# A change to a kernel

A Trainium2 kernel in raw Bass. Each change is traced through the code before it is run; then its result is given, and at the end why.

## The inputs

From the reference program:

~~~python
D_MODEL = 1024
BATCH = 1
SEQ = 256
DEPTH = 2
HGRN_HEADS = 4
HGRN_HEAD_DIM = 128
HGRN_WIDTH = HGRN_HEADS * HGRN_HEAD_DIM
HGRN_CHUNK = 64
SB_HEADS = 8
SB_HEAD_DIM = 64
SB_WIDTH = SB_HEADS * SB_HEAD_DIM
SB_BLOCK = 128
FFN_DIM = 3584
N_EXPERTS = 8
TOP_K = 2
RMS_EPS = 1e-6
IN_WIDTH = 4 * HGRN_WIDTH + 3 * SB_WIDTH + 2 * D_MODEL
GRID_W = 64
CTX_LEN = 256
HEAD_DIM = 64
MIX_WIDTH = D_MODEL
GROUP_WIDTH = MIX_WIDTH // 2
N_Q_HEADS = GROUP_WIDTH // HEAD_DIM
N_KV_HEADS = N_Q_HEADS // 4
KV_WIDTH = N_KV_HEADS * HEAD_DIM
HYENA_WIDTH = GROUP_WIDTH
HYENA_ORDER = 2
HYENA_SHORT_CONV = 3
HYENA_EMB = 33
HYENA_HIDDEN = 64
HYENA_DECAY_TARGET = 1e-2
HYENA_SHORT_DECAY_PCT = 0.3
HYENA_LONG_DECAY_PCT = 1.5
Q_BLOCK = 128
WINDOW = 128
NA_ROWS = 8
NA_COLS = 16
ROPE_THETA = 10000.0
EPS = 1e-6
NEG_INF = -1e30
N_EVEN = (DEPTH + 1) // 2
N_ODD = DEPTH // 2
EVEN_SPLITS = (GROUP_WIDTH, KV_WIDTH, KV_WIDTH, (HYENA_ORDER + 1) * HYENA_WIDTH, GROUP_WIDTH, HYENA_WIDTH)
def setup_inputs(seed=0):
    out = dict(first_inputs(seed))
    for name, value in second_inputs(seed + 1).items():
        if name != "x":
            out[name + "_2"] = value
    return out
def setup_inputs(seed=0):
    import zlib
    import numpy as np
    out = dict(_drawn_inputs(seed))
    spreads = {}
    factors = {'hgrn_lb_logits': 2.962,
     'hgrn_out_norm': 2.982,
     'glob_q_norm_2': 8.0,
     'glob_k_norm_2': 8.0,
     'hy_conv_b_2': 2.693,
     'win_q_norm_2': 8.0,
     'win_k_norm_2': 8.0,
     'win_sink_2': 8.0,
     'nat_q_norm_2': 8.0,
     'nat_k_norm_2': 8.0,
     'nat_rpb_2': 38.292}
    for name, (base, spread) in spreads.items():
        noise = np.random.default_rng([zlib.crc32(name.encode()), seed]).standard_normal(out[name].shape)
        drawn = base * np.exp(spread * noise) if base else spread * noise
        out[name] = jnp.asarray(drawn.astype(out[name].dtype))
    for name, factor in factors.items():
        out[name] = (out[name] * factor).astype(out[name].dtype)
    return out
~~~

## The kernel

This version passes the check below. Parts that the changes do not touch are left out, as marked.

~~~python
from contextlib import ExitStack
import numpy as np
# ... lines 3 to 8 stand in the diff
ALU = mybir.AluOpType
AX = mybir.AxisListType
P = 128
D = 1024
KD = D // P
S = 256
F = 3584
# ... lines 16 to 21 stand in the diff
IN1 = 22
IN2 = 13
ADA = 12
OUTP = 4
FSTEP = F // 256
FFN = 3 * FSTEP
LAYER1 = IN1 + OUTP + OUTP
BLOCK1 = LAYER1 + FFN + LAYER1 + E * FFN
# ... lines 30 to 33 left out
C_Q, C_K, C_V, C_HU, C_G, C_HG = 0, 4, 5, 6, 18, 22
# ... lines 35 to 43 left out
def constants():
# ... lines 45 to 48 left out
    c[:, K_1024:K_1024 + P] = 1.0 / D
# ... lines 50 to 90 left out
def two_blocks(nc, panels, x_in, ctx_in, consts_in, small_in, dft_in, decay_in, pos_in, w1_in, w2_in, w3_in,
               skip_in, rpb_in, out):
    stack = ExitStack()
    with stack:
        def sb(name, words, parts=P, dt=F32):
            return stack.enter_context(nc.sbuf_tensor(name, [parts, words], dt))
        sems = {}
        def sem(name):
            if name not in sems:
                sems[name] = stack.enter_context(nc.semaphore(name))
            return sems[name]
        seen = {}
        def nth(eng, name, k=1):
            key = (eng.engine, name)
            seen[key] = seen.get(key, 0) + k
            return seen[key]
# ... lines 107 to 115 stand in the diff
        rstd = sb("rstd", 512)
        ada = sb("ada", 48)
        ada_a = sb("ada_a", 16)
        cond = sb("cond", 16)
        lbs = sb("lbs", 32)
        stat = sb("stat", 16)
# ... lines 122 to 127 stand in the diff
        c3 = cT[:, :].rearrange("p (k n) -> p k n", k=KD)
        ones1 = cst[:, K_ONE:K_ONE + 1]
        eps1 = cst[:, K_EPS:K_EPS + 1]
        def K(at, n=P):
            return cst[:, at:at + n]
        def bank(b, n=1):
            return ps[:, b:b + n, :].rearrange("p b n -> p (b n)")
        def slot(p, a, b):
            s = p % RING
            return ring[:, s * PW + a:s * PW + b]
# ... lines 138 to 142 left out
        def attention_units(layer):
            us = []
            def gqa(c, half, qt, stream, kind):
                r = slice(half * 64, half * 64 + 64)
                first = 0 if stream == 0 else 2
                us.append(dict(
# ... lines 149 to 151 left out
                    v=lambda n: proj[:, C_V * 512 + (first + n) * P + half * 64:][:, 0:64],
# ... lines 153 to 155 left out
                    y=yT[r, c * 512 + stream * S + qt * P:][:, 0:P]))
            def neighbour(h, qt):
                half, c = h % 2, h // 2
                r = slice(half * 64, half * 64 + 64)
                us.append(dict(
# ... lines 161 to 165 left out
                    y=yT[r, (4 + c) * 512 + qt * P:][:, 0:P]))
# ... lines 167 to 183 left out
        def probs(i):
            return arena[:, 6144 + (i % 3) * 520:][:, 0:520]
        def probsT(i):
# ... lines 187 to 202 stand in the diff
                sp.dma_start(ring[:, s * PW:(s + 1) * PW], panels[bass.ds(p, 1), :, :].rearrange("a p n -> p (a n)")) \
                  .then_inc(LANDED[s], 16)
            sp.dma_start(xT[:, :], x_in).then_inc(sem("inputs_landed"), 16)
            sp.dma_start(sml[:, :], small_in).then_inc(sem("inputs_landed"), 16)
            sp.dma_start(cst[:, :], consts_in).then_inc(sem("inputs_landed"), 16)
            for s in range(RING):
                load(s, s)
            sp.dma_start(cT[:, :], ctx_in).then_inc(sem("context_landed"), 16)
            full = PANELS // RING
            with sp.Fori(1, full) as r:
                for s in range(RING):
                    sp.wait_ge(DONE, r * RING + (s - RING + 1))
                    load(r * RING + s, s)
            for p in range(full * RING, PANELS):
                sp.wait_ge(DONE, p - RING + 1)
                load(p, p % RING)
        @block.tensor
        def _(pe):
            at = [0]
            def mm(o, w, m, start, stop, skip=False):
                return nc.tensor.matmul(o, w, m, start=start, stop=stop, skip_group_check=skip)
            def landed(p, rounds=0):
                pe.wait_ge(LANDED[p % RING], 16 * (p // RING + 1) + rounds * 16)
            def take():
                p = at[0]
                at[0] += 1
                landed(p)
                return p
            def panel_T(p, b, n, rhs):
                for m in range(2):
                    o = bank(b)[:, m * 256:m * 256 + n] if n <= 256 else bank(b + m)
                    for k in range(KD):
                        last = mm(o, slot(p, k * 256 + m * P, k * 256 + (m + 1) * P), rhs(k), k == 0, k == KD - 1)
                return last
            def norm(streams=1):
                pe.wait_ge(sem("squares_ready"), nth(pe, "squares_ready"))
                for s in range(streams):
                    for k in range(KD):
                        last = mm(bank(0)[:, s * S:(s + 1) * S], K(K_1024), h3[:, k, s * S:(s + 1) * S],
                                  k == 0, k == KD - 1)
                last.then_inc(sem("mean_square_ready"), 1)
            def project1():
                pe.wait_ge(sem("h_ready"), nth(pe, "h_ready", KD))
                for p in range(IN1):
# ... lines 247 to 250 left out
                    if p < 18:
                        last = panel_T(q, p % 8, S, lambda k: h3[:, k, 0:S])
                    else:
                        for tb in range(2):
                            for k in range(KD):
                                last = mm(bank(p % 8)[:, tb * S:(tb + 1) * S], h3[:, k, tb * P:(tb + 1) * P],
                                          slot(q, k * 256, (k + 1) * 256), k == 0, k == KD - 1)
                    last.then_inc(DONE, 1)
# ... lines 259 to 299 left out
            def stick():
                pe.wait_ge(sem("hgrn_done"), nth(pe, "hgrn_done"))
                for g in range(2):
                    L = arena[:, g * 3072:g * 3072 + 1536]
                    W = arena[:, g * 3072 + 1536:(g + 1) * 3072]
# ... lines 305 to 323 left out
                    for i in range(4):
# ... lines 325 to 327 left out
                        w = W[:, i * 384:(i + 1) * 384]
# ... lines 329 to 331 left out
            def mix_out():
                pe.wait_ge(sem("o_a_ready"), nth(pe, "o_a_ready"))
                pe.wait_ge(sem("o_b_ready"), nth(pe, "o_b_ready", 2))
                for j in range(2):
                    for br in range(2):
                        q = take()
                        for m in range(4):
                            o = bank(4 * j + 2 * br + m // 2)[:, (m % 2) * S:(m % 2 + 1) * S]
                            for k in range(4):
                                last = mm(o, slot(q, k * 512 + m * P, k * 512 + (m + 1) * P),
                                          y3[:, 4 * br + k, 0:S], k == 0, k == 3)
                        last.then_inc(DONE, 1)
                pe.wait_ge(sem("mixed_ready"), nth(pe, "mixed_ready", 2))
                for j in range(OUTP):
                    panel_T(take(), j, S, lambda k: h3[:, k, 0:S]).then_inc(DONE, 1)
            def ffn(p0, e=0):
                hb = [arena[:, 1024:1536], arena[:, 1536:2048]]
                def up(p, f, r):
                    for j in range(2):
                        landed(p + j, r)
                        panel_T(p + j, 2 * j + f % 2, S, lambda k: h3[:, k, 0:S]).then_inc(DONE, 1)
                def down(p, f, r, count):
                    landed(p, r)
                    pe.wait_ge(sem("hidden_ready"), count)
                    for k in range(2):
                        for m in range(KD):
                            last = mm(bank(4 + m // 2)[:, (m % 2) * S:(m % 2 + 1) * S],
# ... lines 359 to 365 stand in the diff
                for b in range(4):
# ... lines 367 to 378 stand in the diff
                    for k in range(KD):
                        last = mm(bank(1)[:, tb * 8:tb * 8 + 8], h3[:, k, tb * P:(tb + 1) * P],
                                  sml[:, S_ROUT + k * 8:S_ROUT + k * 8 + 8], k == 0, k == KD - 1)
                last.then_inc(sem("logits_ready"), 1)
                for j in range(4):
# ... lines 384 to 386 left out
                    for c in range(4):
                        last = nc.tensor.transpose(bank(j)[:, c * P:(c + 1) * P],
                                                   h3[:, half * 4 + c, tb * P:(tb + 1) * P], K(K_ID))
# ... lines 390 to 405 left out
                last.then_inc(sem("slot_weights_ready"), 1)
# ... lines 407 to 409 left out
            def scatter(e, count):
                for j in range(4):
                    if j >= 2:
                        pe.wait_ge(sem("rows_added"), count + (j - 1))
                    for m in range(2):
                        c = 2 * j + m
                        last = mm(bank(6 + j % 2)[:, m * S:(m + 1) * S], yS[:, c * P:(c + 1) * P],
                                  G[:, bass.ds(e * S, S)], True, True)
# ... lines 418 to 444 stand in the diff
                        for tb in range(2):
                            last = mm(bank(2 + half)[:, c * P:(c + 1) * P],
                                      hN[:, tb * D + (half * 4 + c) * P:][:, 0:P],
                                      SEL[:, bass.ds(e * S + tb * P, P)], tb == 0, tb == 1)
# ... lines 449 to 476 stand in the diff
                project1()
                hgrn()
                stick()
                mix_out()
# ... lines 481 to 489 stand in the diff
                    many = pe.value_load(crowded[0:1, 0:1], min_val=0, max_val=1)
                    with pe.If(many == 1):
                        with pe.Fori(0, E) as e:
                            ffn(at[0], e)
                    with pe.Else():
                        with pe.Fori(0, E) as e:
                            compact_expert(at[0], e)
                        pe.wait_ge(sem("rows_copied"), E + 1)
                        scatter(E, 4 * E)
                    at[0] += E * FFN
            norm()
            def hyena_filters():
                h1 = proj[0:64, 2304:2560]
                h2 = proj[0:64, 2560:2816]
                pe.wait_ge(sem("filter_tables_landed"), nth(pe, "filter_tables_landed", 16 * 7))
# ... lines 505 to 531 left out
            def adaln():
                if at[0] == BLOCK1:
# ... lines 534 to 536 left out
                for p in range(ADA):
                    q = take()
                    for k in range(KD):
                        last = mm(bank(1 + p // 2)[0:2, (p % 2) * 256:(p % 2 + 1) * 256], cond[:, 2 * k:2 * k + 2],
                                  slot(q, k * 256, (k + 1) * 256), k == 0, k == KD - 1)
                    last.then_inc(DONE, 1)
# ... lines 543 to 547 left out
            def project2(layer):
                pe.wait_ge(sem("h_mod_ready"), nth(pe, "h_mod_ready", 2 * KD))
                for p in range(IN2):
# ... lines 551 to 556 left out
                    if layer == 1 and p in (7, 8):
                        for tb in range(4):
                            for k in range(KD):
                                last = mm(bank(b, 2)[:, tb * S:(tb + 1) * S], h3[:, k, tb * P:(tb + 1) * P],
                                          slot(q, k * 256, (k + 1) * 256), k == 0, k == KD - 1)
                    elif p == 2:
                        for k in range(KD):
                            mm(bank(b), slot(q, k * 256, k * 256 + P), h3[:, k, :], k == 0, k == KD - 1)
                        for tb in range(4):
                            for k in range(KD):
                                last = mm(bank(b + 1)[:, tb * P:(tb + 1) * P], h3[:, k, tb * P:(tb + 1) * P],
                                          slot(q, k * 256 + P, (k + 1) * 256), k == 0, k == KD - 1)
                    else:
                        for m in range(2):
                            for k in range(KD):
                                last = mm(bank(b + m)[:, 0:n], slot(q, k * 256 + m * P, k * 256 + (m + 1) * P),
                                          h3[:, k, 0:n], k == 0, k == KD - 1)
                    last.then_inc(DONE, 1)
# ... lines 575 to 673 left out
            def out2(layer):
                n = 512 if layer == 0 else S
                pe.wait_ge(sem("y2_ready"), nth(pe, "y2_ready"))
                for j in range(OUTP):
# ... lines 678 to 682 left out
                    last.then_inc(DONE, 1)
# ... lines 684 to 695 left out
        def _(act):
# ... lines 697 to 701 left out
            def f(o, i, fn, **kw):
                return nc.scalar.activation(o, i, fn, **kw)
            panel = [0]
            def multiplied(k):
                panel[0] += k
                act.wait_ge(DONE, panel[0])
            def norm(first=False, streams=1):
                if first:
# ... lines 710 to 712 left out
                if streams == 2:
                    act.wait_ge(sem("context_landed"), 16)
                    step(f(h3[:, :, 0:S], x3, ACT.Square))
                    f(h3[:, :, S:512], c3, ACT.Square).then_inc(sem("squares_ready"), 1)
                else:
                    f(h3[:, :, 0:S], x3, ACT.Square).then_inc(sem("squares_ready"), 1)
# ... lines 719 to 721 left out
            def project1():
                for p in range(0, IN1, 2):
                    multiplied(1)
                    o = proj[:, p * 512:(p + 1) * 512]
                    f(o, bank(p % 8), ACT.Copy, scale=0.125 if p * 2 in (SQ, SQ + 2) else 1.0) \
                        .then_inc(sem("proj_even_copied"), 1)
                    panel[0] += 1
            def hgrn(layer):
# ... lines 730 to 734 left out
                step(f(q, proj[:, HQ * S:(HQ + 4) * S], ACT.Silu))
                f(proj[:, HOG * S:(HOG + 4) * S], proj[:, HOG * S:(HOG + 4) * S], ACT.Silu) \
# ... lines 737 to 757 left out
                f(arena[:, 8192:8704], bank(4), ACT.Copy).then_inc(sem("cross_copied"), 1)
# ... lines 759 to 763 left out
            def stick():
                for g in range(2):
                    L = arena[:, g * 3072:g * 3072 + 1536]
                    W = arena[:, g * 3072 + 1536:(g + 1) * 3072]
# ... lines 768 to 772 left out
                    f(W, W, ACT.Exp).then_inc(sem("stick_exp_ready"), 1)
                    act.wait_ge(sem("stick_o_ready"), nth(act, "stick_o_ready"))
                    for c in range(2):
                        ins = f(y3[:, 4 + 2 * g + c, 0:S], bank(4 + g)[:, c * S:(c + 1) * S], ACT.Copy)
# ... lines 777 to 779 left out
            def ffn(p0, e=0):
                sg = [arena[:, 0:512], arena[:, 512:1024]]
                def silu(p, f_, more):
                    act.wait_ge(DONE, more + (p + 1))
                    f(sg[f_ % 2], bank(f_ % 2), ACT.Silu).then_inc(sem("gate_silu_ready"), 1)
                silu(p0, 0, e * FFN)
                with act.Fori(0, FSTEP // 2 - 1) as i:
# ... lines 787 to 812 stand in the diff
                norm(first=layer == 0)
                project1()
                hgrn(layer)
                stick()
# ... lines 817 to 823 stand in the diff
                    for tb in range(2):
                        ins = f(rt[:, 16 + 8 * tb:24 + 8 * tb], rt[:, 8 * tb:8 * tb + 8], ACT.Exp,
                                bias=rt[:, 34 + tb:35 + tb])
# ... lines 827 to 839 stand in the diff
                    f(G[:, S:], bank(4, 4), ACT.Copy).then_inc(sem("slot_weights_copied"), 1)
                    act.wait_ge(sem("crowded_ready"), nth(act, "crowded_ready"))
                    many = act.value_load(crowded[0:1, 0:1], min_val=0, max_val=1)
                    with act.If(many == 1):
                        with act.Fori(0, E) as e:
                            ffn(panel[0], e)
                    with act.Else():
                        with act.Fori(0, E) as e:
                            compact_expert(panel[0], e)
# ... lines 849 to 854 stand in the diff
                for _ in range(2):
                    act.wait_ge(sem("filter_phase_ready"), nth(act, "filter_phase_ready"))
                    src = proj[0:64, 2944:3200]
                    dst = proj[0:64, 2304:2560] if _ == 0 else proj[0:64, 2560:2816]
                    f(dst, src, ACT.Sin).then_inc(sem("filter_hidden_ready"), 1)
# ... lines 860 to 864 left out
            def project2(layer):
                for p in range(IN2):
# ... lines 867 to 874 left out
                    f(o, i, ACT.Copy).then_inc(sem("pair_copied"), 1)
            def qk_norm(layer):
# ... lines 877 to 893 left out
                f(gates, gates, ACT.Silu).then_inc(sem("y_gates_ready"), 1)
            def hyena():
                nat = proj[:, (C_HU + 4) * 512:(C_HU + 12) * 512]
                for j in range(8):
                    act.wait_ge(sem("natural_ready"), nth(act, "natural_ready"))
                    f(nat[:, j * 512:(j + 1) * 512], bank(j % 2), ACT.Copy).then_inc(sem("natural_copied"), 1)
            def attend(layer):
                us = attention_units(layer)
                n = len(us)
                def turned_copy(j):
# ... lines 904 to 907 left out
                    f(probsT(j)[:, 0:kk], bank(2 + j % 2)[:, 0:kk], ACT.Copy).then_inc(sem("probsT_ready"), 1)
                for i in range(n + 2):
                    if i < n:
# ... lines 911 to 914 left out
                        if u["kind"] != "plain":
# ... lines 916 to 918 left out
                            f(scores_sb(i)[:, S:512], bank(6 + i % 2)[:, 0:S], ACT.Copy, scale=0.125) \
# ... lines 920 to 939 left out
            for layer in range(2):
                panel[0] += ADA
                if layer == 1:
                    act.wait_ge(sem("y2_ready"), nth(act, "y2_ready"))
                    for h in range(8):
                        for r in range(4):
                            src = bass.AP(rpb_in.tensor, h * 465 + (7 - r) * 31 + 15 - 63, [[1, 64], [31, 4], [1, 64]])
                            dst = arena[(r % 2) * 64:(r % 2) * 64 + 64, (h * 2 + r // 2) * S:(h * 2 + r // 2 + 1) * S]
                            act.dma_start(dst.rearrange("p (a b) -> p a b", a=4), src) \
                               .then_inc(sem("position_bias_landed"), 16)
                act.wait_ge(DONE, panel[0])
                f(arena[0:2, 6144:9216], ps[0:2, 1:7, :].rearrange("p b n -> p (b n)"), ACT.Copy) \
# ... lines 952 to 963 left out
        def _(pool):
            pool.memset(zrow[:, :], 0.0).then_inc(sem("accumulators_free"), 1)
# ... lines 966 to 978 left out
            for o in range(2):
# ... lines 980 to 986 left out
                pool.tensor_tensor(hm, a[:, :, 0, :], a[:, :, 1, :], ALU.subtract).then_inc(sem("taps_combined"), 1)
        @block.vector
        def _(dve):
# ... lines 990 to 995 left out
            panel = [0]
            def multiplied(k):
                panel[0] += k
                dve.wait_ge(DONE, panel[0])
            def signal(ins, name):
                ins.then_inc(sem(name), 1)
                made[name] = made.get(name, 0) + 1
                dve.wait_ge(sem(name), made[name])
            made = {}
# ... lines 1005 to 1026 left out
            def hgrn(layer):
# ... lines 1028 to 1042 left out
                if layer == 0:
                    signal(V.tensor_tensor(e0, lf, z, ALU.subtract), "key_exponent_ready")
                else:
                    step(V.scalar_tensor_tensor(lbs[:, 8:12], lbs[:, 0:4], 0.0, lbs[:, 4:8], ALU.min, ALU.subtract))
                    step(V.tensor_tensor(lbs[:, 12:16], lbs[:, 8:12], lbs[:, 0:4], ALU.subtract))
                    rest = lbs[:, 12:16].unsqueeze(2).to_broadcast([P, 4, S])
                    step(V.tensor_tensor(e0, lf, z, ALU.subtract))
                    signal(V.tensor_tensor(heads(e0), heads(e0), rest, ALU.add), "key_exponent_ready")
                    less = lbs[:, 0:4].unsqueeze(2).to_broadcast([P, 4, S])
                    step(V.tensor_tensor(heads(lf), heads(lf), less, ALU.subtract))
# ... lines 1053 to 1073 left out
                for lv in range(8):
# ... lines 1075 to 1078 left out
                    signal(V.tensor_tensor(v(E[lv % 2]), v(b), v(b)[:, :, B - 1:B].to_broadcast([P, 512 // B, 2 * B]),
                                           ALU.subtract), "level_exponent_ready")
# ... lines 1081 to 1106 left out
            def stick():
                strict = K(K_STRICT).unsqueeze(1).to_broadcast([P, 4, P])
                for g in range(2):
                    L = arena[:, g * 3072:g * 3072 + 1536]
                    W = arena[:, g * 3072 + 1536:(g + 1) * 3072]
# ... lines 1112 to 1119 left out
                    signal(V.tensor_scalar(v(W), z, 0.0, None, ALU.min), "stick_exponent_ready")
                    dve.wait_ge(sem("stick_exp_ready"), nth(dve, "stick_exp_ready"))
                    step(V.tensor_tensor(v(W)[:, :, 0:P], v(W)[:, :, 0:P], strict, ALU.mult))
                    signal(V.tensor_tensor(v(W)[:, :, S:384], v(W)[:, :, S:384], strict, ALU.mult),
                           "stick_weights_ready")
            def mix_out():
                dve.wait_ge(sem("gates_ready"), nth(dve, "gates_ready"))
                for j in range(2):
# ... lines 1128 to 1133 left out
                    signal(V.tensor_tensor(h3[:, 4 * j:4 * j + 4, 0:S], v(ga), v(gb), ALU.add), "mixed_ready")
# ... lines 1135 to 1142 left out
            def ffn(p0, e=0):
                sg = [arena[:, 0:512], arena[:, 512:1024]]
                hb = [arena[:, 1024:1536], arena[:, 1536:2048]]
                def gated(p, f, more, count):
# ... lines 1147 to 1160 stand in the diff
                project1()
                hgrn(layer)
                stick()
# ... lines 1164 to 1172 stand in the diff
                        if j < 3:
                            step(ins)
                        else:
                            signal(ins, "x_done")
                    made["accumulators_free"] = 1
                    announce("accumulators_free")
# ... lines 1179 to 1184 left out
            for tb in range(2):
# ... lines 1186 to 1188 left out
                more = rt[:, 64:128].rearrange("p (a b) -> p a b", a=8)
                tie = rt[:, 128:192].rearrange("p (a b) -> p a b", a=8)
                low = K(K_LOW, 64).rearrange("p (a b) -> p a b", a=8)
                step(V.tensor_tensor(more, other, own, ALU.is_gt))
                step(V.tensor_tensor(tie, other, own, ALU.is_equal))
                step(V.tensor_tensor(tie, tie, low, ALU.mult))
                step(V.tensor_tensor(more, more, tie, ALU.add))
                step(V.tensor_reduce(rt[:, 40 + 8 * tb:48 + 8 * tb], more, AX.X, ALU.add))
# ... lines 1197 to 1225 left out
            for tb in range(2):
                step(V.tensor_tensor(sel4[:, :, tb, :], K(K_IOTA).unsqueeze(1).to_broadcast([P, 8, P]),
                                     place[:, 8 * tb:8 * tb + 8].unsqueeze(2).to_broadcast([P, 8, P]), ALU.is_equal))
# ... lines 1229 to 1253 stand in the diff
                    o = xT[:, j * 512:(j + 1) * 512]
                    V.tensor_tensor(o, o, bank(6 + j % 2), ALU.add).then_inc(sem("rows_added"), 1)
                dve.wait_ge(sem("rows_added"), count + 4)
            def dense_expert(e):
                ffn(panel[0], e)
# ... lines 1259 to 1264 left out
                announce("accumulators_free")
# ... lines 1266 to 1268 left out
            with dve.If(many == 1):
                with dve.Fori(0, E) as e:
                    dense_expert(e)
            with dve.Else():
                with dve.Fori(0, E) as e:
                    compact_expert(panel[0], e)
                add_rows(4 * E)
            panel[0] += E * FFN
# ... lines 1277 to 1279 left out
            def hyena_filters():
                dve.wait_ge(sem("filter_tables_landed"), nth(dve, "filter_tables_landed", 16 * 7))
                arg = proj[0:64, 2944:3200]
                turn = proj[0:64, 3200:3456]
                for n in range(2):
# ... lines 1285 to 1287 left out
                    step(V.tensor_scalar(turn, arg, 1.0 / (2 * PI), None, ALU.mult))
                    step(V.tensor_scalar(turn, turn, 12582912.0, None, ALU.add))
                    step(V.tensor_scalar(turn, turn, 12582912.0, None, ALU.subtract))
                    for part in (6.28125, 0.0019350051879882812, 3.019916050561733e-07):
                        step(V.scalar_tensor_tensor(arg, turn, -part, arg, ALU.mult, ALU.add))
# ... lines 1293 to 1312 left out
            def modulate(layer):
                dve.wait_ge(sem("context_landed"), 16)
                panel[0] += ADA
# ... lines 1316 to 1326 left out
                for k in range(KD):
                    for s, src in enumerate((x3, c3)):
                        o = h3[:, k, s * S:(s + 1) * S]
                        step(V.scalar_tensor_tensor(o, src[:, k, :], ada_a[:, 2 * k + s:2 * k + s + 1],
# ... lines 1331 to 1349 left out
            def hyena():
                dve.wait_ge(sem("y_gates_ready"), nth(dve, "y_gates_ready"))
                for j in range(12):
                    src = proj[:, (C_HU + j) * 512:(C_HU + j + 1) * 512].rearrange("p (s t) -> p s t", s=2)
                    dst = hT[:, j * 512:(j + 1) * 512] if j < 8 else proj[:, (C_HU + j - 8) * 512:(C_HU + j - 7) * 512]
# ... lines 1355 to 1464 left out
def kernel(**inputs):
# ... lines 1466 to 1469 left out
    at = 0
# ... lines 1471 to 1530 left out
    arrays = dict(
        panels=panels, x=tokens(a["x"]), ctx=tokens(a["ctx_2"]), consts=constants(), small=small, dft=dft_tables(),
        decay=decay_table(), position=position_table(), w1=a["hy_w1_2"][0], w2=a["hy_w2_2"][0], w3=a["hy_w3_2"][0],
        skip=a["hy_skip_2"].reshape(1024), rpb=a["nat_rpb_2"][0, :, :, ::-1].reshape(-1))
# ... lines 1535 to 1541 left out
~~~

## The check

Each version is built for the chip and then run in the instruction-level simulator with its race detector on. The run must end, and the outputs must be finite and agree with the reference within bounds. A version can fail by a data race, a semaphore race, a deadlock, NaN or inf, wrong values, a read of memory that it has not written, or a refusal by the build. The simulator fills memory that was never written with NaN and refuses most reads of bytes that still belong to an earlier tile. The race detector takes semaphore waits and drains, with what follows from them, as order. Queue order serves between TensorE's matmuls and transposes, except in the row-tile case below; on another engine it does not order a compute instruction's write after an earlier compute instruction's read, whatever the distance. It also counts as data races, when nothing orders them, two engines on one PSUM bank and 32-partition quadrant, reads included; two matmuls from different row tiles of one tiling mode into one bank and quadrant; and two Pool instructions in which different Q7 cores both read or both write the same 16 partitions, the cores being counted from each operand's start partition. A wait on an engine's compute instruction covers its earlier compute instructions. Most reads of SBUF or PSUM bytes last written under another tensor's name are refused, padding included.

## Change 1, to the kernel above

~~~diff
--- before.py
+++ after.py
@@ -3,6 +3,7 @@
 import concourse.bass as bass
 from concourse import mybir
 F32 = mybir.dt.float32
+F32R = mybir.dt.float32r
 BF16 = mybir.dt.bfloat16
 I32 = mybir.dt.int32
 ACT = mybir.ActivationFunctionType
@@ -16,6 +17,7 @@
 E = 8
 PW = 2048
 RING = 6
+SPLIT = 3
 EPS = 1e-6
 PI = float(np.pi)
 SLOTS = 128
@@ -107,9 +109,13 @@
         ring = sb("ring", RING * PW)
         xT = sb("xT", KD * S)
         cT = sb("cT", KD * S)
+        at_hT = nc.sbuf_base
         hT = sb("hT", KD * 512)
+        at_proj = nc.sbuf_base
         proj = sb("proj", 26 * 512)
+        at_yT = nc.sbuf_base
         yT = sb("yT", KD * 512)
+        at_arena = nc.sbuf_base
         arena = sb("arena", 9728)
         cst = sb("cst", K_N)
         sml = sb("sml", S_N)
@@ -122,6 +128,16 @@
         rt = sb("rt", 400)
         zrow = sb("zrow", 640, dt=BF16)
         ps = stack.enter_context(nc.psum_tensor("ps", [P, 8, 512], F32))
+        def over(name, at, first, words):
+            return nc.alloc_sbuf_tensor_at(name, [P, words], F32R, offset=at + 4 * first)
+        W_high = over("W_high", at_proj, 0, SPLIT * PW)
+        W_low = over("W_low", at_proj, SPLIT * PW, SPLIT * PW)
+        h_high = over("h_high", at_yT, 0, KD * S)
+        h_low = over("h_low", at_yT, KD * S, KD * S)
+        xe_high = over("xe_high", at_hT, 0, KD * P)
+        xe_low = over("xe_low", at_hT, KD * P, KD * P)
+        hid_high = over("hid_high", at_arena, 2048, 1024)
+        hid_low = over("hid_low", at_arena, 3072, 1024)
         h3 = hT[:, :].rearrange("p (k n) -> p k n", k=KD)
         y3 = yT[:, :].rearrange("p (k n) -> p k n", k=KD)
         x3 = xT[:, :].rearrange("p (k n) -> p k n", k=KD)
@@ -187,16 +203,18 @@
             return arena[:, 7704 + (i % 2) * 512:][:, 0:512]
         def scores_sb(i):
             return arena[:, 4096 + (i % 2) * 520:4096 + (i % 2) * 520 + 520]
-        hN = proj[:, 4096:6144]
-        xeT = proj[:, 6144:7168]
-        yS = proj[:, 7168:8192]
-        G = proj[:, 9216:11520]
+        hN = yT[:, 0:2048]
+        yS = yT[:, 2048:3072]
+        G = arena[:, 6144:8448]
         SEL = arena[:, 4096:6144]
         SELW = arena[:, 6144:8192]
         crowded = stack.enter_context(nc.sbuf_tensor("crowded", [1, 1], I32))
         block = stack.enter_context(nc.Block())
         LANDED = [sem(f"panel_landed_{s}") for s in range(RING)]
         DONE = sem("panels_multiplied")
+        def split(t, p, a, b):
+            s = p % SPLIT
+            return t[:, s * PW + a:s * PW + b]
         @block.sync
         def _(sp):
             def load(p, s):
@@ -359,7 +377,6 @@
                                       slot(p, k * D + m * P, k * D + (m + 1) * P),
                                       hb[f % 2][:, k * S:(k + 1) * S], False, True, True)
                     last.then_inc(DONE, 1)
-                h0 = hid[0]
                 er = e * (FFN // RING)
                 up(p0, 0, er)
                 pe.wait_ge(sem("accumulators_free"), e + accs[0])
@@ -367,12 +384,54 @@
                     mm(bank(4 + b), zrow[:, 0:P], zrow[:, P:640], True, False, True)
                 with pe.Fori(0, FSTEP // 2 - 1) as i:
                     up(p0 + 2, 1, er + i)
-                    down(p0 + 4, 0, er + i, e * FSTEP + i * 2 + (h0 + 1))
+                    down(p0 + 4, 0, er + i, e * FSTEP + i * 2 + 1)
                     up(p0 + 5, 0, er + i)
-                    down(p0 + 7, 1, er + i, e * FSTEP + i * 2 + (h0 + 2))
+                    down(p0 + 7, 1, er + i, e * FSTEP + i * 2 + 2)
                 up(p0 + 38, 1, er)
-                down(p0 + 40, 0, er, e * FSTEP + (h0 + FSTEP - 1))
-                down(p0 + 41, 1, er, e * FSTEP + (h0 + FSTEP))
+                down(p0 + 40, 0, er, e * FSTEP + (FSTEP - 1))
+                down(p0 + 41, 1, er, e * FSTEP + FSTEP)
+            def mm3(o, w, m, start, stop, skip=False):
+                mm(o, w[0], m[0], start, False, skip)
+                mm(o, w[0], m[1], False, False, skip)
+                return mm(o, w[1], m[0], False, stop, skip)
+            def W(p, a, b):
+                return split(W_high, p, a, b), split(W_low, p, a, b)
+            def dense_layer(p0):
+                def up(p, b, count):
+                    pe.wait_ge(sem("panel_split"), count)
+                    for m in range(2):
+                        for k in range(KD):
+                            last = mm3(bank(b)[:, m * S:(m + 1) * S], W(p, k * 256 + m * P, k * 256 + (m + 1) * P),
+                                       (h_high[:, k * S:(k + 1) * S], h_low[:, k * S:(k + 1) * S]),
+                                       k == 0, k == KD - 1)
+                    last.then_inc(DONE, 1)
+                def down(p, f, count, hidden):
+                    pe.wait_ge(sem("panel_split"), count)
+                    pe.wait_ge(sem("hidden_split"), hidden)
+                    for k in range(2):
+                        a = (f % 2) * 512 + k * S
+                        for m in range(KD):
+                            last = mm3(bank(4 + m // 2)[:, (m % 2) * S:(m % 2 + 1) * S],
+                                       W(p, k * D + m * P, k * D + (m + 1) * P),
+                                       (hid_high[:, a:a + S], hid_low[:, a:a + S]), False, True, True)
+                    last.then_inc(DONE, 1)
+                pe.wait_ge(sem("h_split"), nth(pe, "h_split", KD))
+                up(p0, 0, 1)
+                up(p0 + 1, 2, 2)
+                pe.wait_ge(sem("accumulators_free"), 1)
+                for b in range(4):
+                    mm(bank(4 + b), zrow[:, 0:P], zrow[:, P:640], True, False, True)
+                with pe.Fori(0, FSTEP // 2 - 1) as i:
+                    up(p0 + 2, 1, i * 6 + 3)
+                    up(p0 + 3, 3, i * 6 + 4)
+                    down(p0 + 4, 0, i * 6 + 5, i * 2 + 1)
+                    up(p0 + 5, 0, i * 6 + 6)
+                    up(p0 + 6, 2, i * 6 + 7)
+                    down(p0 + 7, 1, i * 6 + 8, i * 2 + 2)
+                up(p0 + 38, 1, 39)
+                up(p0 + 39, 3, 40)
+                down(p0 + 40, 0, 41, FSTEP - 1)
+                down(p0 + 41, 1, 42, FSTEP)
             def router():
                 pe.wait_ge(sem("h_ready"), nth(pe, "h_ready", KD))
                 for tb in range(2):
@@ -418,27 +477,28 @@
                     last.then_inc(sem("rows_spread"), 1)
             def compact_expert(p0, e):
                 hd = [arena[:, 1024:1280], arena[:, 1536:1792]]
-                hT2 = [arena[:, 1280:1536], arena[:, 1792:2048]]
-                er = e * (FFN // RING)
-                def up(p, b, r):
-                    landed(p, r)
+                e1 = e * FFN + FFN
+                f1 = e * FSTEP + FSTEP
+                def up(p, b, count):
+                    pe.wait_ge(sem("panel_split"), count)
                     for k in range(KD):
-                        last = mm(bank(b)[:, 0:S], xeT[:, k * P:(k + 1) * P], slot(p, k * 256, (k + 1) * 256),
-                                  k == 0, k == KD - 1)
+                        last = mm3(bank(b)[:, 0:S], (xe_high[:, k * P:(k + 1) * P], xe_low[:, k * P:(k + 1) * P]),
+                                   W(p, k * 256, (k + 1) * 256), k == 0, k == KD - 1)
                     last.then_inc(DONE, 1)
                 def turn(f, count):
-                    pe.wait_ge(sem("c_hidden_ready"), count)
+                    pe.wait_ge(sem("hidden_made"), count)
                     for k in range(2):
                         last = nc.tensor.transpose(bank(6)[:, k * P:(k + 1) * P], hd[f % 2][:, k * P:(k + 1) * P],
                                                    K(K_ID))
-                    last.then_inc(sem("c_hidden_turned"), 1)
-                def down(p, f, r, count):
-                    landed(p, r)
-                    pe.wait_ge(sem("c_hidden_copied"), count)
+                    last.then_inc(sem("hidden_turned"), 1)
+                def down(p, f, count, hidden):
+                    pe.wait_ge(sem("panel_split"), count)
+                    pe.wait_ge(sem("hidden_split"), hidden)
                     for k in range(2):
+                        a = (f % 2) * 512 + k * P
                         for n in range(2):
-                            last = mm(bank(4 + n), hT2[f % 2][:, k * P:(k + 1) * P],
-                                      slot(p, k * D + n * 512, k * D + (n + 1) * 512), False, True, True)
+                            last = mm3(bank(4 + n), (hid_high[:, a:a + P], hid_low[:, a:a + P]),
+                                       W(p, k * D + n * 512, k * D + (n + 1) * 512), False, True, True)
                     last.then_inc(DONE, 1)
                 for half in range(2):
                     for c in range(4):
@@ -449,28 +509,29 @@
                 last.then_inc(sem("tokens_gathered"), 1)
                 pe.wait_ge(sem("rows_copied"), e + 1)
                 scatter(e, e * 4)
-                pe.wait_ge(sem("tokens_copied"), e * 2 + 2)
-                up(p0, 0, er)
+                pe.wait_ge(sem("tokens_split"), e + 1)
+                up(p0, 0, e1 + 1)
                 for b in range(2):
                     mm(bank(4 + b), zrow[:, 0:P], zrow[:, P:640], True, False, True)
                 pe.wait_ge(sem("rows_added"), e * 4 + 4)
-                up(p0 + 1, 2, er)
+                up(p0 + 1, 2, e1 + 2)
                 with pe.Fori(0, FSTEP // 2 - 1) as i:
-                    up(p0 + 2, 1, er + i)
-                    turn(0, e * FSTEP + i * 2 + 1)
-                    up(p0 + 3, 3, er + i)
-                    down(p0 + 4, 0, er + i, e * FSTEP + i * 2 + 1)
-                    up(p0 + 5, 0, er + i)
-                    turn(1, e * FSTEP + i * 2 + 2)
-                    up(p0 + 6, 2, er + i)
-                    down(p0 + 7, 1, er + i, e * FSTEP + i * 2 + 2)
-                up(p0 + 38, 1, er)
-                turn(0, e * FSTEP + (FSTEP - 1))
-                up(p0 + 39, 3, er)
-                down(p0 + 40, 0, er, e * FSTEP + (FSTEP - 1))
-                turn(1, e * FSTEP + FSTEP)
-                down(p0 + 41, 1, er, e * FSTEP + FSTEP)
-            hid, accs = [0], [1]
+                    s, h = e1 + i * 6, f1 + i * 2
+                    up(p0 + 2, 1, s + 3)
+                    turn(0, h + 1)
+                    up(p0 + 3, 3, s + 4)
+                    down(p0 + 4, 0, s + 5, h + 1)
+                    up(p0 + 5, 0, s + 6)
+                    turn(1, h + 2)
+                    up(p0 + 6, 2, s + 7)
+                    down(p0 + 7, 1, s + 8, h + 2)
+                up(p0 + 38, 1, e1 + 39)
+                turn(0, f1 + (FSTEP - 1))
+                up(p0 + 39, 3, e1 + 40)
+                down(p0 + 40, 0, e1 + 41, f1 + (FSTEP - 1))
+                turn(1, f1 + FSTEP)
+                down(p0 + 41, 1, e1 + 42, f1 + FSTEP)
+            accs = [1]
             pe.wait_ge(sem("inputs_landed"), 48)
             for layer in range(2):
                 norm()
@@ -481,9 +542,8 @@
                 norm()
                 if layer == 0:
                     pe.wait_ge(sem("h_ready"), nth(pe, "h_ready", KD))
-                    ffn(at[0])
+                    dense_layer(at[0])
                     at[0] += FFN
-                    hid[0] += FSTEP
                     accs[0] += 2
                 else:
                     router()
@@ -787,26 +847,48 @@
                     silu(p0 + 2, 1, e * FFN + i * 6)
                     silu(p0 + 5, 0, e * FFN + i * 6)
                 silu(p0 + 38, 1, e * FFN)
-            def compact_expert(p0, e):
-                sg = [arena[:, 0:256], arena[:, 512:768]]
-                hT2 = [arena[:, 1280:1536], arena[:, 1792:2048]]
+            def high_part(p, before, rounds):
+                act.wait_ge(LANDED[p % RING], rounds * 16 + 16 * (p // RING + 1))
+                act.wait_ge(DONE, before + (p - 2))
+                f(split(W_high, p, 0, PW), ring[:, (p % RING) * PW:(p % RING + 1) * PW], ACT.Copy) \
+                    .then_inc(sem("panel_high"), 1)
+            def silu_and_high(p0, e, before, n, src, made):
+                sg = [arena[:, 0:n], arena[:, 512:512 + n]]
+                eF, eR = e * FFN, e * (FFN // RING)
                 def silu(p, f_, more):
                     act.wait_ge(DONE, more + (p + 1))
-                    f(sg[f_ % 2], bank(f_ % 2)[:, 0:S], ACT.Silu).then_inc(sem("c_gate_silu_ready"), 1)
-                def copy(f_, count):
-                    act.wait_ge(sem("c_hidden_turned"), count)
-                    f(hT2[f_ % 2], bank(6)[:, 0:S], ACT.Copy).then_inc(sem("c_hidden_copied"), 1)
+                    f(sg[f_ % 2], bank(f_ % 2)[:, 0:n], ACT.Silu).then_inc(sem("gate_activated"), 1)
+                def hidden(f_, count):
+                    act.wait_ge(sem(made), count)
+                    a = (f_ % 2) * 512
+                    f(hid_high[:, a:a + n], src(f_), ACT.Copy).then_inc(sem("hidden_high"), 1)
+                silu(p0, 0, eF)
+                for p in range(2, 5):
+                    high_part(p0 + p, eF, eR)
+                with act.Fori(0, FSTEP // 2 - 1) as i:
+                    for j in range(1, 3):
+                        silu(p0 + 3 * j - 1, j, eF + i * 6)
+                        hidden(j - 1, before + i * 2 + j)
+                        for p in range(3 * j + 2, 3 * j + 5):
+                            high_part(p0 + p, eF + i * 6, eR + i)
+                silu(p0 + 38, 1, eF)
+                hidden(0, before + (FSTEP - 1))
+                high_part(p0 + 41, eF, eR)
+                hidden(1, before + FSTEP)
+            def dense_layer(p0):
+                high_part(p0, 0, 0)
+                for k in range(KD):
+                    act.wait_ge(sem("h_ready"), nth(act, "h_ready", 1 if k else KD + 1))
+                    f(h_high[:, k * S:(k + 1) * S], h3[:, k, 0:S], ACT.Copy).then_inc(sem("h_high_ready"), 1)
+                high_part(p0 + 1, 0, 0)
+                hb = [arena[:, 1024:1536], arena[:, 1536:2048]]
+                silu_and_high(p0, 0, 0, 512, lambda f_: hb[f_ % 2], "hidden_made")
+            def compact_expert(p0, e):
+                high_part(p0, e * FFN, e * (FFN // RING))
                 act.wait_ge(sem("tokens_gathered"), e + 1)
-                f(xeT[:, 0:512], bank(2), ACT.Copy).then_inc(sem("tokens_copied"), 1)
-                silu(p0, 0, e * FFN)
-                with act.Fori(0, FSTEP // 2 - 1) as i:
-                    silu(p0 + 2, 1, e * FFN + i * 6)
-                    copy(0, e * FSTEP + i * 2 + 1)
-                    silu(p0 + 5, 0, e * FFN + i * 6)
-                    copy(1, e * FSTEP + i * 2 + 2)
-                silu(p0 + 38, 1, e * FFN)
-                copy(0, e * FSTEP + (FSTEP - 1))
-                copy(1, e * FSTEP + FSTEP)
+                f(xe_high[:, :], bank(2, 2), ACT.Copy).then_inc(sem("tokens_high"), 1)
+                high_part(p0 + 1, e * FFN, e * (FFN // RING))
+                silu_and_high(p0, e, e * FSTEP, 256, lambda f_: bank(6)[:, 0:S], "hidden_turned")
                 act.wait_ge(DONE, e * FFN + (p0 + FFN))
                 f(yS, bank(4, 2), ACT.Copy).then_inc(sem("rows_copied"), 1)
             for layer in range(2):
@@ -817,7 +899,7 @@
                 panel[0] += 2 * OUTP
                 norm()
                 if layer == 0:
-                    ffn(panel[0])
+                    dense_layer(panel[0])
                     panel[0] += FFN
                 else:
                     act.wait_ge(sem("router_max_ready"), nth(act, "router_max_ready"))
@@ -827,13 +909,6 @@
                         if tb == 0:
                             step(ins)
                     ins.then_inc(sem("router_exp_ready"), 1)
-                    act.dma_start(proj[0:64, 0:2048], w3_in).then_inc(sem("filter_tables_landed"), 16)
-                    act.dma_start(proj[0:33, 2048:2304], pos_in).then_inc(sem("filter_tables_landed"), 16)
-                    act.dma_start(proj[0:33, 2816:2880], w1_in).then_inc(sem("filter_tables_landed"), 16)
-                    act.dma_start(proj[0:64, 2880:2944], w2_in).then_inc(sem("filter_tables_landed"), 16)
-                    act.dma_start(proj[:, 8192:9216], decay_in).then_inc(sem("filter_tables_landed"), 16)
-                    act.dma_start(proj[:, 11776:12800], skip_in.partition_broadcast(P)) \
-                       .then_inc(sem("filter_tables_landed"), 16)
                     act.wait_ge(sem("h_turned"), nth(act, "h_turned"))
                     f(hN, bank(0, 4), ACT.Copy).then_inc(sem("h_tokens_copied"), 1)
                     act.wait_ge(sem("slot_weights_ready"), nth(act, "slot_weights_ready"))
@@ -849,6 +924,13 @@
                     panel[0] += E * FFN
             norm()
             act.wait_ge(sem("combine_free"), nth(act, "combine_free"))
+            act.dma_start(proj[0:64, 0:2048], w3_in).then_inc(sem("filter_tables_landed"), 16)
+            act.dma_start(proj[0:33, 2048:2304], pos_in).then_inc(sem("filter_tables_landed"), 16)
+            act.dma_start(proj[0:33, 2816:2880], w1_in).then_inc(sem("filter_tables_landed"), 16)
+            act.dma_start(proj[0:64, 2880:2944], w2_in).then_inc(sem("filter_tables_landed"), 16)
+            act.dma_start(proj[:, 8192:9216], decay_in).then_inc(sem("filter_tables_landed"), 16)
+            act.dma_start(proj[:, 11776:12800], skip_in.partition_broadcast(P)) \
+               .then_inc(sem("filter_tables_landed"), 16)
             act.dma_start(arena[:, 4096:6144], dft_in).then_inc(sem("filter_tables_landed"), 16)
             f(cond[:, :], sml[:, S_COND:S_COND + 16], ACT.Silu).then_inc(sem("cond_ready"), 1)
             def hyena_filters():
@@ -1147,14 +1229,54 @@
                     dve.wait_ge(DONE, more + (p + 2))
                     dve.wait_ge(sem("gate_silu_ready"), count)
                     V.tensor_tensor(hb[f % 2], sg[f % 2], bank(2 + f % 2), ALU.mult).then_inc(sem("hidden_ready"), 1)
-                h0 = hid[0]
-                gated(p0, 0, e * FFN, e * FSTEP + (h0 + 1))
+                gated(p0, 0, e * FFN, e * FSTEP + 1)
                 with dve.Fori(0, FSTEP // 2 - 1) as i:
-                    gated(p0 + 2, 1, e * FFN + i * 6, e * FSTEP + i * 2 + (h0 + 2))
-                    gated(p0 + 5, 0, e * FFN + i * 6, e * FSTEP + i * 2 + (h0 + 3))
-                gated(p0 + 38, 1, e * FFN, e * FSTEP + (h0 + FSTEP))
+                    gated(p0 + 2, 1, e * FFN + i * 6, e * FSTEP + i * 2 + 2)
+                    gated(p0 + 5, 0, e * FFN + i * 6, e * FSTEP + i * 2 + 3)
+                gated(p0 + 38, 1, e * FFN, e * FSTEP + FSTEP)
                 dve.wait_ge(DONE, e * FFN + (p0 + FFN))
-            hid = [0]
+            def low_part(p, count):
+                dve.wait_ge(sem("panel_high"), count)
+                V.tensor_tensor(split(W_low, p, 0, PW), ring[:, (p % RING) * PW:(p % RING + 1) * PW],
+                                split(W_high, p, 0, PW).bitcast(F32), ALU.subtract).then_inc(sem("panel_split"), 1)
+            def hidden_and_low(p0, more, first, before, n, src):
+                sg = [arena[:, 0:n], arena[:, 512:512 + n]]
+                hb = [arena[:, 1024:1024 + n], arena[:, 1536:1536 + n]]
+                def hidden(p, f, more, count):
+                    dve.wait_ge(DONE, more + (p + 2))
+                    dve.wait_ge(sem("gate_activated"), count)
+                    V.tensor_tensor(hb[f % 2], sg[f % 2], bank(2 + f % 2)[:, 0:n], ALU.mult) \
+                        .then_inc(sem("hidden_made"), 1)
+                def hidden_low(f, count):
+                    dve.wait_ge(sem("hidden_high"), count)
+                    a = (f % 2) * 512
+                    V.tensor_tensor(hid_low[:, a:a + n], src(f), hid_high[:, a:a + n].bitcast(F32), ALU.subtract) \
+                        .then_inc(sem("hidden_split"), 1)
+                low_part(p0 + 2, first + 3)
+                hidden(p0, 0, more, before + 1)
+                low_part(p0 + 3, first + 4)
+                low_part(p0 + 4, first + 5)
+                with dve.Fori(0, FSTEP // 2 - 1) as i:
+                    for j in range(1, 3):
+                        hidden_low(j - 1, before + i * 2 + j)
+                        low_part(p0 + 3 * j + 2, first + i * 6 + (3 * j + 3))
+                        hidden(p0 + 3 * j - 1, j, more + i * 6, before + i * 2 + (j + 1))
+                        low_part(p0 + 3 * j + 3, first + i * 6 + (3 * j + 4))
+                        low_part(p0 + 3 * j + 4, first + i * 6 + (3 * j + 5))
+                hidden_low(0, before + (FSTEP - 1))
+                low_part(p0 + 41, first + 42)
+                hidden(p0 + 38, 1, more, before + FSTEP)
+                hidden_low(1, before + FSTEP)
+            def dense_layer(p0):
+                low_part(p0, 1)
+                for k in range(KD):
+                    dve.wait_ge(sem("h_high_ready"), nth(dve, "h_high_ready"))
+                    V.tensor_tensor(h_low[:, k * S:(k + 1) * S], h3[:, k, 0:S], h_high[:, k * S:(k + 1) * S].bitcast(F32),
+                                    ALU.subtract).then_inc(sem("h_split"), 1)
+                low_part(p0 + 1, 2)
+                hb = [arena[:, 1024:1536], arena[:, 1536:2048]]
+                hidden_and_low(p0, 0, 0, 0, 512, lambda f: hb[f % 2])
+                dve.wait_ge(DONE, p0 + FFN)
             dve.wait_ge(sem("inputs_landed"), 48)
             for layer in range(2):
                 norm(S_MIX + layer * KD)
@@ -1164,9 +1286,8 @@
                 mix_out()
                 norm(S_FFN + layer * KD)
                 if layer == 0:
-                    ffn(panel[0])
+                    dense_layer(panel[0])
                     panel[0] += FFN
-                    hid[0] += FSTEP
                     for j in range(4):
                         o = xT[:, j * 512:(j + 1) * 512]
                         ins = V.tensor_tensor(o, o, bank(4 + j), ALU.add)
@@ -1229,25 +1350,19 @@
                 step(V.tensor_tensor(selw4[:, :, tb, :], sel4[:, :, tb, :],
                                      rt[:, 200 + 8 * tb:208 + 8 * tb].unsqueeze(2).to_broadcast([P, 8, P]), ALU.mult))
             announce("weighted_selection_ready")
+            dve.wait_ge(sem("slot_weights_ready"), nth(dve, "slot_weights_ready"))
             step(V.memset(G[:, 0:S], 0.0))
             signal(V.memset(yS, 0.0), "rows_copied")
             announce("accumulators_free")
             def compact_expert(p0, e):
-                sg = [arena[:, 0:256], arena[:, 512:768]]
-                hd = [arena[:, 1024:1280], arena[:, 1536:1792]]
-                def gated(p, f, more, count):
-                    dve.wait_ge(DONE, more + (p + 2))
-                    dve.wait_ge(sem("c_gate_silu_ready"), count)
-                    V.tensor_tensor(hd[f % 2], sg[f % 2], bank(2 + f % 2)[:, 0:S], ALU.mult) \
-                        .then_inc(sem("c_hidden_ready"), 1)
-                dve.wait_ge(sem("tokens_gathered"), e + 1)
-                V.tensor_copy(xeT[:, 512:1024], bank(3)).then_inc(sem("tokens_copied"), 1)
+                first = e * FFN + FFN
+                low_part(p0, first + 1)
+                dve.wait_ge(sem("tokens_high"), e + 1)
+                V.tensor_tensor(xe_low[:, :], bank(2, 2), xe_high[:, :].bitcast(F32), ALU.subtract) \
+                    .then_inc(sem("tokens_split"), 1)
                 add_rows(e * 4)
-                gated(p0, 0, e * FFN, e * FSTEP + 1)
-                with dve.Fori(0, FSTEP // 2 - 1) as i:
-                    gated(p0 + 2, 1, e * FFN + i * 6, e * FSTEP + i * 2 + 2)
-                    gated(p0 + 5, 0, e * FFN + i * 6, e * FSTEP + i * 2 + 3)
-                gated(p0 + 38, 1, e * FFN, e * FSTEP + FSTEP)
+                low_part(p0 + 1, first + 2)
+                hidden_and_low(p0, e * FFN, first, e * FSTEP + FSTEP, 256, lambda f: bank(6)[:, 0:S])
             def add_rows(count):
                 for j in range(4):
                     dve.wait_ge(sem("rows_spread"), count + (j + 1))
~~~

### Trace

1. The hunks, in order.
 - F32R and SPLIT=3 are added.
 - Addresses `at_hT`, `at_proj`, `at_yT`, `at_arena` are taken, and eight F32R tensors are laid over them.
 - hN and yS move to yT, G moves to arena 6144:8448, xeT goes, and `split` is added.
 - PE: h0/hid leave `ffn`; `mm3`, `W` and `dense_layer` are new; `compact_expert` waits on panel_split, hidden_made, hidden_split and tokens_split.
 - ACT: `high_part` and `silu_and_high` are new, and six filter DMAs move behind combine_free.
 - DVE: `low_part` and `hidden_and_low` are new, with a wait on slot_weights_ready before the memset of G.

2. Extents of the overlays. W_high covers proj words 0:6144 and W_low 6144:12288, of 13312. h_high and h_low fill yT's 4096. xe_high and xe_low take hT 0:2048 of 4096. hid_high and hid_low take arena 2048:4096, between hb (ending at 2048) and SEL (4096). Each sits inside its host, and none of the live pairs overlap.

3. Names: is any byte read under a name that did not write it last? `high_part` writes all 2048 words of a W_high slot and `low_part` all of a W_low slot before PE reads. h_high and h_low are written for eight k; xe over 1024 words each; hid over 512 (dense) or 256 (compact), with PE reading the same range. The subtractions read F32R bytes through `bitcast(F32)` of the same tensor. Later, layer 1 refills proj and yT under their own names, the filter DMAs rewrite proj, the final `norm` rewrites `h3[:, :, 0:S]`, and `norm` with `streams=2` rewrites `h3[:, :, S:512]`. The left-out readers cannot be checked, but the printed ones agree.

4. Panel counts. p0 for the dense layer is 30; 30%6=0 and 30%3=0. A loop trip advances six panels, so ring and split slots repeat. `FSTEP // 2 - 1` is 6 trips. ACT makes panels 0, 1, then 2–4, then 5–10 in trip 0, 35–40 in trip 5, then 41: 42 in all. DVE's counts run 1, 2, 3, 4, 5, then 6–11, up to 36–41, then 42. PE's waits are 1, 2, then 3–8, up to 33–38, then 39–42. For the experts p0=102, with 102%6=0, and the base is e*42+42, the 42 being the dense layer's.

5. Split slot reuse: can ACT overwrite a slot that PE still reads? `act.wait_ge(DONE, before + (p - 2))` means panels up to p-3 are multiplied, and p-3 is the slot's last owner. That multiplication waited for panel_split, hence for DVE's reads. W_low inherits it through panel_high. The ring slot is reloaded after DONE of the panel, which follows both its readers. Closed.

6. Dense deadlock check, trip 0.
 - ACT: panels 0 and 1, silu (DONE 31), panels 2, 3 and 4 (DONE 30, 31, 32). DVE: low 2, hidden 0 (DONE 32, gate 1), low 3, low 4.
 - PE passes up 2 at split 3. ACT silu at DONE 33, hidden at made 1, panels 5, 6, 7 at DONE 33, 34, 35.
 - DONE 35 is down(p0+4), needing split 5 and hidden_split 1; DVE's `hidden_low` follows low 4 and needs hidden_high 1, which ACT has already issued. No cycle.
 - j=2: silu DONE 36 needs split 6, which is low 5, ahead of hidden on DVE. Panel 10 needs DONE 38, down(p0+7), with split 8 and hidden_split 2, both ahead.
 - The end: hidden_made 13 comes from trip 5's j=2; DONE p0+40 needs split 40, made in trip 5; then splits 41, 42 and hidden_split 13, 14.

7. Dense bank and buffer reuse. up(p0+5) rewrites bank 0; split 6 follows DVE's hidden(p0), which waited for silu's gate 1, so both readers of banks 0 and 2 are over. The same wait protects sg[0]. hb[0] is rewritten by DVE itself after `hidden_low` read it, and queue order would not serve. The wait `DONE >= p0+7` lies behind PE's down(p0+4), which waited for hidden_split 1. That orders it.

8. h_ready on ACT: the first wait is `KD + 1`, 9, as eight increments belong to the mix norm; the rest climb to 16. h_split reaches 8 for PE. hidden_ready and gate_silu_ready are no longer touched in layer 0, so dropping h0 gives expert 0 count 1. accumulators_free stays at accs 1 then 3.

9. Compact turn: bank 6 is read by ACT (high) and then DVE (low). DVE waits hidden_high, so the reads do not meet. PE rewrites bank 6 only after down's hidden_split. At an expert's start scatter uses banks 6 and 7, after hidden_split f1; turn follows rows_added e*4+4. ACT waits hidden_turned from e*14, DVE hidden_high from e*14+14, PE hidden_made from e*14+14: each matches whether the dense layer increments that name. Middle trip e=3, i=2: PE's `s` is 168+12=180, and DVE's first+i*6 is the same.

10. Compact order: PE's tokens_gathered releases ACT's xe_high, then DVE's xe_low, then tokens_split e+1. DVE's add_rows comes before low_part(p0+1), while PE scatters before up(p0+1); scatter needs rows_added only from j=2. No cycle. Both reads of banks 2 and 3 end before PE's up into bank 2. Overwriting hT 0:2048 is behind h_turned, and the crowded branch, which needs h3, never runs it.

11. G over SELW: SELW is arena 6144:8192, which PE transposes into banks 4 to 7. Could the memset destroy it first? `dve.wait_ge(sem("slot_weights_ready"), ...)` precedes it, and ACT's G copy has its own such wait. PE reaches that increment through weighted_selection_ready, announced earlier. yS and hN replace yT bytes whose mix_out reads lie behind the layer's x update.

12. The filter DMAs: six plus dft still give 16*7. They write proj after combine_free, later than the experts' W reads. The gates read from proj in layer 0's mix_out are finished before ACT's first `high_part`, through x_done and norm.

13. Legality and numbers. Matmul pairs are F32R on both sides, outputs at most 512 columns; the vector operations have at most one PSUM input, as the Trainium skill's PSUM page demands. In down, every mm3 adds with start False to the bank zeroed by zrow. High×high, high×low and low×high drop only low×low. The Trainium skill does not say how F32R rounds; writing through an F32R output is what makes the high part.

14. Weighing: no count disagrees and no cycle shows. The riskiest access is the three-slot reuse of W_high, closed by `act.wait_ge(DONE, before + (p - 2))`. What stays open is builder behaviour on the overlaid F32R tensors and the left-out lines. The forecast is a pass.

Verdict before the run: it passes the check (chance of passing: 80 in 100).

### Result

The version passed the check.

## Why change 1 passed

A near version read memory that it had not written, or went out of bounds:

~~~text
RuntimeError: Attempt to read data for sbuf tensor proj (id: 10) accessed memory that's potentially conflicting with
  - W_high_49 (line 132, 
~~~

From that version to this one:

~~~diff
--- before.py
+++ after.py
@@ -889,5 +889,5 @@
                 f(xe_high[:, :], bank(2, 2), ACT.Copy).then_inc(sem("tokens_high"), 1)
                 high_part(p0 + 1, e * FFN, e * (FFN // RING))
-                silu_and_high(p0, e, e * FSTEP + FSTEP, 256, lambda f_: bank(6)[:, 0:S], "hidden_turned")
+                silu_and_high(p0, e, e * FSTEP, 256, lambda f_: bank(6)[:, 0:S], "hidden_turned")
                 act.wait_ge(DONE, e * FFN + (p0 + FFN))
                 f(yS, bank(4, 2), ACT.Copy).then_inc(sem("rows_copied"), 1)
@@ -1238,7 +1238,6 @@
             def low_part(p, count):
                 dve.wait_ge(sem("panel_high"), count)
-                s = p % SPLIT
                 V.tensor_tensor(split(W_low, p, 0, PW), ring[:, (p % RING) * PW:(p % RING + 1) * PW],
-                                proj[:, s * PW:(s + 1) * PW], ALU.subtract).then_inc(sem("panel_split"), 1)
+                                split(W_high, p, 0, PW).bitcast(F32), ALU.subtract).then_inc(sem("panel_split"), 1)
             def hidden_and_low(p0, more, first, before, n, src):
                 sg = [arena[:, 0:n], arena[:, 512:512 + n]]
@@ -1252,5 +1251,5 @@
                     dve.wait_ge(sem("hidden_high"), count)
                     a = (f % 2) * 512
-                    V.tensor_tensor(hid_low[:, a:a + n], src(f), arena[:, 2048 + a:2048 + a + n], ALU.subtract) \
+                    V.tensor_tensor(hid_low[:, a:a + n], src(f), hid_high[:, a:a + n].bitcast(F32), ALU.subtract) \
                         .then_inc(sem("hidden_split"), 1)
                 low_part(p0 + 2, first + 3)
@@ -1273,5 +1272,5 @@
                 for k in range(KD):
                     dve.wait_ge(sem("h_high_ready"), nth(dve, "h_high_ready"))
-                    V.tensor_tensor(h_low[:, k * S:(k + 1) * S], h3[:, k, 0:S], yT[:, k * S:(k + 1) * S],
+                    V.tensor_tensor(h_low[:, k * S:(k + 1) * S], h3[:, k, 0:S], h_high[:, k * S:(k + 1) * S].bitcast(F32),
                                     ALU.subtract).then_inc(sem("h_split"), 1)
                 low_part(p0 + 1, 2)
@@ -1360,5 +1359,5 @@
                 low_part(p0, first + 1)
                 dve.wait_ge(sem("tokens_high"), e + 1)
-                V.tensor_tensor(xe_low[:, :], bank(2, 2), hT[:, 0:KD * P], ALU.subtract) \
+                V.tensor_tensor(xe_low[:, :], bank(2, 2), xe_high[:, :].bitcast(F32), ALU.subtract) \
                     .then_inc(sem("tokens_split"), 1)
                 add_rows(e * 4)
~~~

The change could most easily have broken at the split itself. ACT writes the high part through `W_high`, a tensor laid over proj's bytes, and DVE must read those bytes back to form the low part. The printed version reads them as `split(W_high, p, 0, PW).bitcast(F32)`, so writer and reader share one name, and `dve.wait_ge(sem("panel_high"), count)` orders the two.

The near version read `proj[:, s * PW:(s + 1) * PW]` in `low_part` instead. Its message names exactly this pair, a read of proj against W_high_49, and among the differing lines only `low_part` reads proj. The first such read, `low_part(p0, 1)` in `dense_layer`, is likely the one refused.

The reads of `arena[:, 2048 + a:2048 + a + n]`, `yT` and `hT` had the same flaw for hid_high, h_high and xe_high. They come later, and no run shows them failing. One more line differs: the near version gave `compact_expert`'s `silu_and_high` the base `e * FSTEP + FSTEP` for its waits on `hidden_turned`, a name that the dense layer never raises. By the printed code that wait could not be met, since PE's `down` would wait for `hidden_split` in turn; it too comes later than the refused read, and no run shows it.

The deciding rule comes from the stated check and the message: most reads of bytes last written under another tensor's name are refused. In `low_part` the addresses and the ordering wait are the same in both versions, so the refusal concerns the name. Whether the near version's `low_part` would give right bytes on a chip was not run.

Reuse of the three slots is held by `act.wait_ge(DONE, before + (p - 2))`.

The trace in hindsight. The forecast was right. Step 3 decided it: it asked whether any byte is read under a name that did not write it last, and closed that with `bitcast(F32)` of the same tensor, the very point where the near version failed. Step 5's slot reuse recounts correctly: panels up to p-3 are multiplied. Step 9's count for ACT, `hidden_turned` from e*14, is the base that the near version had wrong.

The claims about earlier readers of proj and yT in steps 11 and 12 ("through x_done and norm", "behind the layer's x update") and the place of combine_free rest on left-out lines. In step 13, what an F32R output does is a guess.

The pass settles, for the simulator, the doubt about the builder accepting the overlaid F32R tensors. It does not settle F32R rounding on a chip.

To carry over. When a change lays a new tensor over another's SBUF bytes, check that every read of what the new tensor wrote uses the new tensor's name, with a bitcast where the dtype differs, since this checker refuses most reads under the host's name even where a semaphore orders the pair.
